# A change to a kernel

A Trainium2 kernel in raw Bass. Each change is traced through the code before it is run; then its result is given, and at the end why.

## The inputs

From the reference program:

~~~python
D_MODEL = 1024
BATCH = 1
SEQ = 256
DEPTH = 2
N_MIXERS = 2
N_MLSTM_LAYERS = (DEPTH + N_MIXERS - 1) // N_MIXERS
N_ATTN_LAYERS = DEPTH // N_MIXERS
MLSTM_HEADS = 4
MLSTM_QK_DIM = D_MODEL // (2 * MLSTM_HEADS)
MLSTM_V_DIM = D_MODEL // MLSTM_HEADS
MLSTM_CHUNK = 128
MLSTM_N_GATES = 4 * MLSTM_HEADS
MLSTM_IN_WIDTH = 2 * MLSTM_HEADS * MLSTM_QK_DIM + 2 * D_MODEL + MLSTM_N_GATES
FGATE_BIAS_LO = 3.0
FGATE_BIAS_HI = 6.0
ATTN_HEAD_DIM = 64
ATTN_Q_HEADS = D_MODEL // ATTN_HEAD_DIM
ATTN_KV_HEADS = 4
ATTN_GROUP = ATTN_Q_HEADS // ATTN_KV_HEADS
WINDOW = 128
ATTN_BLOCK = 128
ATTN_IN_WIDTH = (ATTN_Q_HEADS + 2 * ATTN_KV_HEADS) * ATTN_HEAD_DIM
ROPE_THETA = 10000.0
D_FF = -(-(8 * D_MODEL) // (3 * 256)) * 256
EPS = 1e-6
DEPTH_2 = 1
N_META = 16
BLOCK_Q = 128
RMS_EPS = 1e-6
MLA_HEADS = 16
MLA_Q_RANK = 256
MLA_KV_RANK = 128
MLA_NOPE_DIM = 64
MLA_ROPE_DIM = 32
MLA_V_DIM = 64
MLA_WIDTH = MLA_HEADS * MLA_V_DIM
FOX_HEADS = 16
FOX_HEAD_DIM = 64
def setup_inputs(seed=0):
    out = dict(first_inputs(seed))
    for name, value in second_inputs(seed + 1).items():
        if name != "x":
            out[name + "_2"] = value
    return out
def setup_inputs(seed=0):
    import zlib
    import numpy as np
    out = dict(_drawn_inputs(seed))
    spreads = {}
    factors = {'mlstm_norm_w': 3.129, 'attn_sink': 40.634, 'norm_ffn_w': 3.12}
    for name, (base, spread) in spreads.items():
        noise = np.random.default_rng([zlib.crc32(name.encode()), seed]).standard_normal(out[name].shape)
        drawn = base * np.exp(spread * noise) if base else spread * noise
        out[name] = __import__('jax').numpy.asarray(drawn.astype(out[name].dtype))
    for name, factor in factors.items():
        out[name] = (out[name] * factor).astype(out[name].dtype)
    return out
~~~

## The kernel

This version passes the check below. Parts that the changes do not touch are left out, as marked.

~~~python
from contextlib import ExitStack
import numpy as np
import concourse.bass as bass
from concourse import mybir
from concourse.alu_op_type import AluOpType as ALU
F32 = mybir.dt.float32
F32R = mybir.dt.float32r
I32 = mybir.dt.int32
ACT = mybir.ActivationFunctionType
AX = mybir.AxisListType.X
P = 128
R = 2
S = P * R
M = 16
L = M + S
D = 1024
KT = D // P
CH = 512
# ... lines 19 to 28 left out
C_AKV, C_AQ, C_AOUT = 19, 20, 22
C_C0, C_FK, C_FQ, C_FV, C_ZM, C_GA, C_BRM, C_ZF, C_GB, C_BRF, C_OUT = 35, 36, 38, 40, 42, 43, 46, 48, 49, 52, 54
# ... lines 31 to 81 left out
USE = acc_plan()
OUT_PARTS = ((0, slice(0, D)), (1, slice(0, CH)), (1, slice(CH, D)))
A_HALVES = {0: (C_AOUT, 0), 4: (C_AOUT, 1), 7: (C_AOUT + 1, 0)}
ST_TILES = {"m_out": 8, "f0": 8, "x1": 8, "a_out": 8, "f1": 8, "u": 8, "cqkv": 3, "o_mla": 8, "o_fox": 8, "mixed": 8}
LAST = {("fk", 3): C_FK, ("fk", 7): C_FK + 1, ("fq", 3): C_FQ, ("fq", 7): C_FQ + 1}
for _name, _c in (("mv", C_MV), ("mout", C_MOUT), ("aout", C_AOUT), ("zm", C_ZM), ("brm", C_BRM),
                  ("ga", C_GA), ("zf", C_ZF), ("brf", C_BRF), ("gb", C_GB), ("out", C_OUT)):
    for _j in range(2):
        LAST[(_name, _j, 1)] = _c + _j * STRIDE.get(_name, 1)
for _j in range(2):
    LAST[("fv", _j, 2)] = C_FV + _j
del LAST[("brf", 1, 1)]
HALVES = {0: [(C_FK + 2, 0), (C_FK + 2, 1)]}
for _n, _keys in enumerate(RIDERS):
    if LAST.get(_keys[-1], N_CHUNKS) + 2 < N_CHUNKS and _n + 1 < 2 * NH:
        _c = LAST[_keys[-1]] + 2
        _at = _n + (len(_keys) == 2)
        HALVES.setdefault(_at, []).append((_c, 0))
        HALVES.setdefault(_at + (_c != C_FK + 3), []).append((_c, 1))
# ... lines 101 to 110 left out
def two_blocks(nc, w_main, w_side, params, rows, c_l0, c_l1, c_b2, ident_d, x_d, x_t, meta_d, pos_d, out_d):
    ctx = ExitStack()
    with ctx:
        def sb(name, shape, dt=F32):
            return ctx.enter_context(nc.sbuf_tensor(name, shape, dt))
        def sem(name):
            return ctx.enter_context(nc.semaphore(name))
        bank = [ctx.enter_context(nc.psum_tensor(f"bank{i}", [P, 512], F32)) for i in range(8)]
        acc, tp = bank[0:2], bank[2:4]
        sc_bank, as_bank = (bank[4], bank[3]), (bank[2], bank[3], bank[4], bank[6])
        def tp_bank(n):
            return bank[2] if ST["o_mla"] <= n < ST["o_fox"] + FOX_EARLY else tp[n % 2]
# ... lines 123 to 125 left out
        s_raw = sb("s_raw", [P, 2, D])
        s_hi = sb("s_hi", [P, 2, D], F32R)
        s_lo = sb("s_lo", [P, 2, D], F32R)
        h = sb("h", [P, R, D])
# ... lines 130 to 150 left out
        y_hi = s_hi[:, :, :].rearrange("p a b -> p (a b)").rearrange("p (k t) -> p k t", k=KT)
        y_lo = s_lo[:, :, :].rearrange("p a b -> p (a b)").rearrange("p (k t) -> p k t", k=KT)
# ... lines 153 to 156 left out
        XN = ar(4224, R, D)
        xt = ar(0, KT, S)
        mqT, mkT, m_kn = ar(0, H0, S), ar(1024, H0, S), ar(2048, R, H0, DK)
        v_aug, o_gate = ar(6272, R, H0, VW), ar(8336, R, D)
# ... lines 161 to 176 left out
        cosT, sinT, a_o = ar(14720, S), ar(14976, S), ar(6272, R, D)
# ... lines 178 to 182 left out
        fkT, fqT, f_v, f_vm = ar(0, 8, L), ar(2176, 8, S), s_raw[:, :, :], ar(6272, D)
        kT, v_m, v_mm = ar(7296, NH, L), ar(11648, R, D), ar(13696, D)
        o_fox, y_mix = ar(7296, R, D), ar(9344, R, D)
# ... lines 186 to 188 left out
        meta_v = [v_mm[:, 0:CH], v_mm[:, CH:D], f_vm[:, 0:CH], f_vm[:, CH:D]]
# ... lines 190 to 193 left out
        out_sq = ar(11648, CH)
# ... lines 195 to 197 left out
        hm, um, m_tmp = ar(11904, D), ar(12928, D), ar(3328, KT, M)
        sq = ar(9840, D)
# ... lines 200 to 202 left out
        o_mla = XN
# ... lines 204 to 208 left out
        row_g = ar(6272, D)
        x_landed, w_first = [sem("x_landed0"), sem("x_landed1")], sem("w_first")
        q_hi_ok, q_lo_ok, r0_ok, r0_ps, gates_ps, mk_ps, mk_ok = (
            sem(n) for n in ("q_hi_ok", "q_lo_ok", "r0_ok", "r0_ps", "gates_ps", "mk_ps", "mk_ok"))
        par_landed, xt_landed = sem("par_landed"), [sem("xt_landed0"), sem("xt_landed1")]
        xt_hi, xt_lo = sem("xt_hi"), sem("xt_lo")
        w_landed = [sem("w_landed0"), sem("w_landed1")]
        w_hi_ok, w_lo_ok = sem("w_hi_ok"), sem("w_lo_ok")
        s_landed = [sem("s_landed0"), sem("s_landed1")]
        s_hi_ok, s_lo_ok, s_used = sem("s_hi_ok"), sem("s_lo_ok"), sem("s_used")
        acc_ready = [sem("acc_ready0"), sem("acc_ready1")]
        acc_free = [sem("acc_free0"), sem("acc_free1")]
        tp_ready, st_hi_ok, st_lo_ok = sem("tp_ready"), sem("st_hi_ok"), sem("st_lo_ok")
        xn_ready = sem("xn_ready")
        h_ready, h_half = sem("h_ready"), sem("h_half")
        av_ok = sem("av_ok")
        um_ok, um_ps, um_g, um_hi, um_lo, ru_ok, ru_ps, rrow_ok = (
            sem(n) for n in ("um_ok", "um_ps", "um_g", "um_hi", "um_lo", "ru_ok", "ru_ps", "rrow_ok"))
        hg_ok = sem("hg_ok")
        rs_ok, rb_ps = sem("rs_ok"), sem("rb_ps")
        ss_ok = sem("ss_ok")
        in_landed, meta_landed, c0_landed, c1_landed, c2_landed = (
            sem("in_landed"), sem("meta_landed"), sem("c0_landed"), sem("c1_landed"), sem("c2_landed"))
        pos_landed, rowg_landed = sem("pos_landed"), [sem("rowg_landed0"), sem("rowg_landed1")]
        silu_ok, g_tp, g_hi_ok, g_lo_ok = sem("silu_ok"), sem("g_tp"), sem("g_hi_ok"), sem("g_lo_ok")
        one_ok = sem("one_ok")
        out_landed = sem("out_landed")
# ... lines 236 to 238 left out
        gr_ok, fa_ok, fe_ok, rows_ok, hl_ok, mc_ps, mc_ok = (sem(n) for n in ("gr_ok", "fa_ok", "fe_ok", "rows_ok", "hl_ok", "mc_ps", "mc_ok"))
        kn_ps, kn_ok, bc_ps, t_ok, in_ps, ei_ok = (sem(n) for n in ("kn_ps", "kn_ok", "bc_ps", "t_ok", "in_ps", "ei_ok"))
        s0_ps, wt_ok, sd_ok, kw_ok, c_ps, c_ok, qi_ok = (sem(n) for n in ("s0_ps", "wt_ok", "sd_ok", "kw_ok", "c_ps", "c_ok", "qi_ok"))
        n_ps, rd_ok, hf_ok, n_done, hs_ok, va_ok = (sem(n) for n in ("n_ps", "rd_ok", "hf_ok", "n_done", "hs_ok", "va_ok"))
        og1_ok = sem("og1_ok")
        n_bank = (bank[6], bank[7], bank[4], bank[6])
        c_bank = (bank[5], bank[7])
        ang_ok, tab_ok, rot_ok, es_in, es_ok = (sem(n) for n in ("ang_ok", "tab_ok", "rot_ok", "es_in", "es_ok"))
        sc_ps, nm_ok, p_ok, pt_ps, pt_ok, ptm_ok, o_ps, o_ok = (
            sem(n) for n in ("sc_ps", "nm_ok", "p_ok", "pt_ps", "pt_ok", "ptm_ok", "o_ps", "o_ok"))
        k_ok, cum_ok = sem("k_ok"), sem("cum_ok")
        f_ps, f1_ok, f2_ok, ncum_ok, kpe_ps, kp_ok, kr_ps = (
            sem(n) for n in ("f_ps", "f1_ok", "f2_ok", "ncum_ok", "kpe_ps", "kp_ok", "kr_ps"))
# ... lines 252 to 258 stand in the diff
        @block.sync
        def _(sp):
            def main_half(c, g):
                dst = w_raw[:, g, :, :].rearrange("p k n -> p (k n)")
                sp.dma_start(dst, w_main[c, g]).then_inc(w_landed[g], 16)
            def main(c):
                for g in range(2):
# ... lines 266 to 300 left out
            for c, units in ((C_FK, (U_K, U_V)), (C_FK + 1, (U_Q, U_Q + 1)), (C_FQ, (U_Q + 2,)), (C_FQ + 1, (U_Q + 3,))):
# ... lines 302 to 304 left out
            with sp.Fori(C_FV, N_CHUNKS) as c:
                main(c)
            out_rows = out_d.rearrange("(r p) d -> p r d", p=P)
            for i, (r, part) in enumerate(OUT_PARTS):
                sp.wait_ge(z_ok, Z_GATED + i + 1)
                sp.dma_start(out_rows[:, r, part], XN[:, r, part]).then_inc(out_landed, 16)
            sp.wait_ge(out_landed, 16 * len(OUT_PARTS))
        @block.gpsimd
        def _(pool):
# ... lines 314 to 322 left out
            for hh in range(H0):
# ... lines 324 to 338 left out
                n = USE[("mo", hh // 2, hh % 2)]
                pool.wait_ge(acc_free[n % 2], n // 2 + 1)
# ... lines 341 to 343 left out
            pool.dma_start(hm[0:M, :], meta_d).then_inc(meta_landed, 16)
            pool.dma_start(a_mask, c_l1.rearrange("p (r s) -> p r s", r=R)).then_inc(c1_landed, 16)
            pool.dma_start(pos_i[:, :], pos_d.to_broadcast([P, S])).then_inc(pos_landed, 16)
            pool.wait_ge(h_ready, 3)
            pool.dma_start(b2c, c_b2[:, 0:L + S]).then_inc(c2_landed, 16)
            pool.dma_start(b2k, c_b2[:, L + S:]).then_inc(c2_landed, 16)
# ... lines 350 to 360 stand in the diff
                pe.matmul(out, ah, bh, start=first, stop=False)
                pe.matmul(out, ah, bl, start=False, stop=False)
                return pe.matmul(out, al, bh, start=False, stop=last)
            def acc_wait(key):
                n = USE[key]
                if n >= 2:
                    pe.wait_ge(acc_free[n % 2], n // 2)
                return acc[n % 2]
            def done(ins, key):
                ins.then_inc(acc_ready[USE[key] % 2], 1)
            def tok_cols(t):
                return slice(0, P) if t == 2 else slice(M + t * P, M + (t + 1) * P)
            def part_a(c, key, t, k0, k1, sh=x_hi, sl=x_lo, n0=0, n1=CH, moved=0):
                bank_ = acc_wait(key) if k0 == 0 else acc[USE[key] % 2]
# ... lines 375 to 384 left out
            def part_meta(c, key, k0, k1):
                bank_ = acc_wait(key) if k0 == 0 else acc[USE[key] % 2]
# ... lines 387 to 394 left out
            def part_b(c, key, b, t0, k0=0, k1=KT):
                bank_ = acc_wait(key) if k0 == 0 else acc[USE[key] % 2]
# ... lines 397 to 403 left out
            def evacuated(*keys):
                for key in keys:
                    pe.wait_ge(acc_free[USE[key] % 2], USE[key] // 2 + 1)
# ... lines 407 to 435 left out
            def xn(r, k):
                return XN[:, r, k * P:(k + 1) * P]
# ... lines 438 to 443 left out
            def halves_tile(c, key, b0, k, to=None):
                bank_ = to
                if to is None:
                    bank_ = acc_wait(key) if k == 0 else acc[USE[key] % 2]
# ... lines 448 to 467 left out
            for k0 in (0, KT // 2):
                for i in range(2):
# ... lines 470 to 473 left out
                    elif i == 0:
                        pe.wait_ge(r0_ok, 1)
                        pe.wait_ge(in_landed, 16)
                        for r in range(R):
                            turned = pe.transpose(bank[4][:, r * P:(r + 1) * P], stat[:, 24 + r:25 + r].to_broadcast([P, P]), ident[:, :])
                        turned.then_inc(r0_ps, 1)
# ... lines 480 to 559 left out
            def m_out_tiles(k):
                for r in range(R):
                    part_a(C_MOUT, ("mout", 0, r), r, k, k + 1, sh=y_hi, sl=y_lo, moved=M)
# ... lines 563 to 571 left out
            mixer_rest("mout", C_MOUT, "f0", y_hi, y_lo)
            def ffn(layer, mixer, next_st):
                name, c0, u0 = f"ffn{layer}", C_FFN[layer], U_DOWN[layer]
                n0 = USE[(name, 0, 0)]
                def up(f, j, transposes):
                    slot = (c0 + j) % 2
                    for r in range(R):
                        b_ = (n0 + r) % 2
                        pe.wait_ge(acc_free[b_], (n0 + r) // 2 + f)
                        for k in range(KT):
# ... lines 582 to 586 left out
                            ins = mm3(acc[b_][:, :], x_hi[:, k, cols], x_lo[:, k, cols],
                                      w_hi[:, slot, k, :], w_lo[:, slot, k, :], k == 0, k == KT - 1)
                        ins.then_inc(acc_ready[b_], 1)
                def turn(f):
                    for r in range(R):
                        pe.wait_ge(acc_free[(n0 + r) % 2], (n0 + r) // 2 + f + 1)
# ... lines 593 to 625 left out
                def first(k, r):
# ... lines 627 to 629 left out
                    ins = mm3(acc[(n0 + r) % 2][:, :], x_hi[:, k, cols], x_lo[:, k, cols],
# ... lines 631 to 633 left out
                for r in range(R):
                    pe.wait_ge(acc_free[(n0 + r) % 2], (n0 + r) // 2)
# ... lines 636 to 663 left out
            def a_value_tiles(k):
                bank_ = acc_wait(("av",)) if k == 0 else acc[USE[("av",)] % 2]
# ... lines 666 to 717 left out
            def a_out_turn(k):
# ... lines 719 to 722 left out
                to_stationary("a_out", lambda r, k: a_o[:, r, k * P:(k + 1) * P], None, 0, ks=(k,))
            def a_out_tiles(k):
                st_wait("a_out", k)
                for r in range(R):
                    part_a(C_AOUT, ("aout", 0, r), r, k, k + 1, sh=y_hi, sl=y_lo, moved=M)
# ... lines 728 to 759 left out
            mixer_rest("aout", C_AOUT, "f1", y_hi, y_lo)
# ... lines 761 to 770 left out
            part_b(C_FK, ("fk", 0), 0, 0)
# ... lines 772 to 779 left out
            part_b(C_FK, ("fk", 1), 1, 0)
            pe.wait_ge(kp_ok, 1)
            pe.matmul(bank[6][:, 0:L], k_sum[0:64, :], kp[0:64, :], start=True, stop=True).then_inc(kr_ps, 1)
            part_b(C_FK, ("fk", 2), 2, 0)
# ... lines 784 to 787 left out
            part_b(C_FK, ("fk", 3), 3, 0, 0, KT // 2)
            cqkv_turn(2)
            part_b(C_FK, ("fk", 3), 3, 0, KT // 2, KT)
# ... lines 791 to 816 left out
            def mla_query(n):
                if n < 3:
                    b = acc_wait(("uq", n))
                else:
                    b = bank[2]
                    if n > 3:
                        pe.wait_ge(uq_ok, n - 3)
# ... lines 824 to 833 left out
                else:
                    ins.then_inc(uq_ps, 1)
# ... lines 836 to 871 left out
            def meta_turn(g):
                pe.wait_ge(mp_ok, GROUP * (g + 1))
                if g == 0:
                    pe.wait_ge(uq_ok, GROUP + 1)
                pe.wait_ge(st_lo_ok, (ST["o_mla"], ST["o_mla"] + 4, ST["o_mla"] + 8, ST["o_fox"] + FOX_EARLY)[g])
# ... lines 877 to 885 left out
            def spread(key):
                i = list(SPREADS.values()).index(key)
                pe.wait_ge(uq_ok, list(SPREADS)[i] + 1)
# ... lines 889 to 896 left out
            def rider(key, half):
                kind = key[0]
                if kind in ("fk", "fq"):
                    b = key[1]
                    c = (C_FK if kind == "fk" else C_FQ) + b // 4
                    part_b(c, key, b % 4, 0 if kind == "fk" else M)
                    return
                c = {"fv": C_FV, "zm": C_ZM, "brm": C_BRM, "ga": C_GA, "zf": C_ZF, "brf": C_BRF, "gb": C_GB,
                     "out": C_OUT}[kind] + key[1] * STRIDE.get(kind, 1)
                if kind == "fv" and key[2] == 0:
                    pe.wait_ge(xm_ok, 1)
                    part_meta(c, key, 4 * half, 4 * half + 4)
                    return
                t = key[2] - 1 if kind == "fv" else key[2]
                y = kind in ("brm", "brf")
                part_a(c, key, t, 4 * half, 4 * half + 4, sh=y_hi if y else x_hi, sl=y_lo if y else x_lo,
                       moved=M if y else 0)
            def riders(keys, half):
                if len(keys) == 2:
                    rider(keys[half], 0)
                elif keys:
                    rider(keys[0], half)
            def head_scores(n):
                if n < 3:
                    evacuated(("uq", n))
                else:
                    pe.wait_ge(uq_ok, n - 2)
# ... lines 924 to 934 left out
            def o_fox_turn(k):
                to_stationary("o_fox", lambda r, k: o_fox[:, r, k * P:(k + 1) * P], z_ok, 10, ks=(k,))
# ... lines 937 to 991 left out
            def o_fox_rows(r, k):
                return o_fox[:, r, k * P:(k + 1) * P]
            def mixed_rows(r, k):
                return y_mix[:, r, k * P:(k + 1) * P]
            y_tiles("o_fox", o_fox_rows, {FOX_EARLY: 12}, C_BRF, [("brf", 0, r) for r in range(R)], y_hi, y_lo, M, FOX_EARLY)
            for half in range(2):
                rider(("brf", 1, 0), half)
            to_stationary("mixed", mixed_rows, z_ok, 14, ks=range(2))
            for half in range(2):
                rider(("brf", 1, 1), half)
            y_tiles("mixed", mixed_rows, {4: 16}, C_OUT, [("out", 0, r) for r in range(R)], x_hi, x_lo, 0, 2)
            for r in range(R):
                for half in range(2):
                    rider(("out", 1, r), half)
        @block.scalar
        def _(act):
            def split_main(c, slot):
                for g in range(2):
                    act.wait_ge(w_landed[g], 16 * c + 16)
                    act.activation(w_hi[:, slot, 4 * g:4 * g + 4, :], w_raw[:, g, :, :], ACT.Copy).then_inc(w_hi_ok, 1)
            def split_side(u, after=None):
                act.wait_ge(s_landed[u % 2], 16 * (u // 2 + 1))
                if after is not None:
                    act.wait_ge(acc_ready[USE[after] % 2], USE[after] // 2 + 1)
                act.activation(s_hi[:, u % 2, :], s_raw[:, u % 2, :], ACT.Copy).then_inc(s_hi_ok, 1)
            def acc_in(key):
                n = USE[key]
                act.wait_ge(acc_ready[n % 2], n // 2 + 1)
                return acc[n % 2]
            def freed(ins, key):
                ins.then_inc(acc_free[USE[key] % 2], 1)
                if key in LAST and [key] not in RIDERS and LAST[key] + 2 < N_CHUNKS:
                    split_main(LAST[key] + 2, LAST[key] % 2)
            def carry(out, key, width=CH, scale=1.0, rows=P):
                b = acc_in(key)
                freed(act.activation(out, b[0:rows, 0:width], ACT.Copy, scale=scale), key)
            def meta_in(out, rest, key, width):
                b = acc_in(key)
                act.activation(rest[0:M, 0:width], b[2 * M:3 * M, 0:width], ACT.Copy)
                act.activation(out, b[0:M, 0:width], ACT.Copy).then_inc(acc_free[USE[key] % 2], 1)
# ... lines 1032 to 1040 left out
            def sums(name, src, after, value, scratch=XN):
                act.wait_ge(after, value)
                for r in range(R):
                    ins = act.activation(scratch[:, r, :], src[:, r, :], ACT.Square, accum_out=stat[:, r:r + 1])
                ins.then_inc(ss_ok, 1)
# ... lines 1046 to 1055 left out
            def split_half(c, slot, g):
                act.wait_ge(w_landed[g], 16 * c + 16)
                act.activation(w_hi[:, slot, 4 * g:4 * g + 4, :], w_raw[:, g, :, :], ACT.Copy).then_inc(w_hi_ok, 1)
            act.wait_ge(one_ok, 1)
            act.activation(stat[:, 30:31], stat[:, 30:31], ACT.Square)
            act.wait_ge(par_landed, 16)
            for k in range(KT):
# ... lines 1063 to 1072 left out
                if k in (5, 6):
                    r = k - 5
                    act.wait_ge(x_landed[r], 16)
                    ins = act.activation(XN[:, r, :], h[:, r, :], ACT.Square, accum_out=stat[:, r:r + 1])
                    if r:
                        ins.then_inc(ss_ok, 1)
            split_side(0)
            split_half(1, 1, 0)
            split_half(1, 1, 1)
# ... lines 1082 to 1085 left out
            acc_in(("mq", 1))
# ... lines 1087 to 1094 left out
            for c in range(2):
                for r in range(R):
# ... lines 1097 to 1100 left out
                    else:
                        key = ("mv", c, r)
                        act.activation(v_aug[:, r, 2 * c:2 * c + 2, 0:DV], acc_in(key)[:, :], ACT.Copy,
                                       scale=stat[:, 24 + r:25 + r]).then_inc(acc_free[USE[key] % 2], 1)
# ... lines 1105 to 1107 left out
            def squares(hh):
                act.wait_ge(n_done, 2 * hh + 2)
                for r in range(R):
                    ins = act.activation(m_sq[:, 4 * r + hh, :], XN[:, r, hh * DV:(hh + 1) * DV], ACT.Square,
                                         accum_out=stat[:, 4 * (hh // 2) + 2 * r + hh % 2:4 * (hh // 2) + 2 * r + hh % 2 + 1])
                if hh % 2:
                    ins.then_inc(ss_ok, 1)
            def gate_in_0(hh):
                key = ("mo", hh // 2, hh % 2)
                b = acc_in(key)
                freed(act.activation(o_gate[:, hh % 2, hh // 2 * CH:(hh // 2 + 1) * CH], b[:, :], ACT.Tanh,
                                     scale=half_0[:, hh % 2:hh % 2 + 1]), key)
            m2_tile = lambda k: y_hi[:, k, :]
            for hh in range(H0):
# ... lines 1122 to 1133 left out
                split_half(C_MO + 1 + hh // 2, 1 - hh // 2, hh % 2)
# ... lines 1135 to 1141 left out
                for r in range(R):
                    n = 4 * hh + 2 * r
                    act.wait_ge(rd_ok, 2 * hh + r + 1)
                    act.activation(XN[:, r, hh * DV:(hh + 1) * DV], n_bank[2 * r][:, 0:DV], ACT.Copy,
# ... lines 1146 to 1150 left out
            def mixer_out(name, c, ffn_st, gain):
                acc_in((name, 0, 1))
# ... lines 1153 to 1158 left out
                def square(r):
                    return act.activation(XN[:, r, :], h[:, r, :], ACT.Square, accum_out=stat[:, r:r + 1])
                tile(0, 1)
                acc_in((name, 1, 1))
# ... lines 1163 to 1168 left out
                square(1).then_inc(ss_ok, 1)
# ... lines 1170 to 1175 left out
                split_half(c + 3, slot, 1)
            mixer_out("mout", C_MOUT, "f0", "norm_ffn0")
            def ffn(layer, after):
                c0, u0, n0 = C_FFN[layer], U_DOWN[layer], USE[(f"ffn{layer}", 0, 0)]
                def gate(f):
                    for r in range(R):
                        act.wait_ge(acc_ready[(n0 + r) % 2], (n0 + r) // 2 + f + 1)
                        act.activation(ffn_nat[:, 0, r, :], acc[(n0 + r) % 2][:, 0:256], ACT.Silu,
                                       scale=stat[:, 24 + r:25 + r]).then_inc(silu_ok, 1)
                def turned(f, hi=ffh):
                    act.wait_ge(g_tp, FB * layer + f + 1)
                    act.activation(hi, bank[2][:, :].rearrange("p (k t) -> p k t", k=2), ACT.Copy).then_inc(g_hi_ok, 1)
                def block_(f, j, last=False, first=False):
                    if not first:
                        turned(f - 1)
# ... lines 1191 to 1193 left out
                    for s in range(2):
                        slot = (u0 + s) % 2
                        hi = s_hi[:, slot, :]
                        if last and s:
                            turned(f, last_gh)
# ... lines 1199 to 1207 left out
                turned(0)
                split_main(c0 + 2, c0 % 2)
                block_(1, 1, first=True)
                if layer == 0:
                    act.wait_ge(meta_landed, 16)
                    act.activation(um[0:M, :], hm[0:M, :], ACT.Square, accum_out=stat[0:M, 0:1]).then_inc(ss_ok, 1)
# ... lines 1214 to 1223 left out
                for g in range(2):
                    split_half(c0 + FB + 1, c0 % 2, g)
# ... lines 1226 to 1236 left out
            acc_in(("ak",))
            for g in range(2):
                split_half(C_AQ + 1, (C_AQ + 1) % 2, g)
# ... lines 1240 to 1259 left out
            for n in range(NH):
# ... lines 1261 to 1263 left out
                act.activation(a_pt[:, n % 2, :, :], bank[5][:, :].rearrange("p (a b) -> p a b", a=4), ACT.Copy).then_inc(pt_ok, 1)
                if n + NG - 1 < NH:
                    a_exps(n + NG - 1)
                if n in A_HALVES:
                    c, g = A_HALVES[n]
                    split_half(c, c % 2, g)
# ... lines 1270 to 1277 stand in the diff
            def u_():
                def square(row, col):
                    act.drain()
                    return act.activation(sq, row, ACT.Square, accum_out=stat[:, col:col + 1])
                gains = lambda k: gain_u[:, k:k + 1]
                split_st("u", x_tile(x_hi), gains, ks=range(4))
                act.wait_ge(h_ready, 4)
                square(h[:, 0, :], 0)
                split_st("u", x_tile(x_hi), gains, ks=(4,))
                square(h[:, 1, :], 1).then_inc(ss_ok, 1)
# ... lines 1288 to 1291 left out
                square(XN[:, 0, :], 2)
                split_st("u", x_tile(x_hi), gains, ks=(7,))
                square(XN[:, 1, :], 3).then_inc(ss_ok, 1)
# ... lines 1295 to 1301 left out
            for i in range(3):
                act.activation(cqn[:, i, 0:256], cn[:, i, 0:256], ACT.Square, accum_out=stat[:, i:i + 1])
                ins = act.activation(cqn[:, i, 256:384], cn[:, i, 256:384], ACT.Square, accum_out=stat[:, 3 + i:4 + i])
            ins.then_inc(ss_ok, 1)
            act.activation(stat[:, 31:32], stat[:, 31:32], ACT.Exp, scale=0.0)
            split_main(C_FK + 1, (C_FK + 1) % 2)
# ... lines 1308 to 1312 left out
            for p in range(0, 8, 2):
                if p % 4 < 2:
                    b = acc_in(("uk", p))
# ... lines 1316 to 1347 left out
            def gate_in(key):
                b = acc_in(key)
# ... lines 1350 to 1358 left out
                out = y_mix if key[0] == "ga" else XN
                freed(act.activation(out[:, key[2], key[1] * CH:(key[1] + 1) * CH], b[:, :], ACT.Tanh,
                                     scale=half_u[:, key[2]:key[2] + 1]), key)
            def turn_halves(n):
                for c, g in HALVES.get(n, ()):
                    split_half(c, c % 2, g)
            def rider(key):
                kind = key[0]
                if kind in ("fk", "fq"):
                    if key in LAST:
                        acc_in(key)
                elif kind == "fv":
                    if key[1:] == (0, 0):
                        act.wait_ge(s_lo_ok, N_UNITS)
                    cols = slice(key[1] * CH, (key[1] + 1) * CH)
                    if key[2] == 0:
                        meta_in(f_vm[0:M, cols], fv_rest, key, CH)
                    else:
                        carry(f_v[:, key[2] - 1, cols], key, scale=scale_u[:, key[2] - 1:key[2]])
                elif kind in ("brm", "brf"):
                    if key in LAST and LAST[key] + 2 < N_CHUNKS:
                        acc_in(key)
                        if [key] not in RIDERS:
                            split_main(LAST[key] + 2, LAST[key] % 2)
                elif kind == "out":
                    carry(o_fox[:, key[2], key[1] * CH:(key[1] + 1) * CH], key)
                else:
                    gate_in(key)
# ... lines 1387 to 1400 left out
            for n in range(2 * NH):
# ... lines 1402 to 1404 left out
                if len(keys) == 2:
                    rider(keys[0])
                if n == 2 * NH - 1:
                    meta_turned(GROUP_ENDS[n])
                if n in MLA_TURNS:
                    split_st("o_mla", lambda k: y_hi[:, k, :], ks=MLA_TURNS[n])
                if n in FOX_TURNS:
                    split_st("o_fox", lambda k: y_hi[:, k, :], ks=FOX_TURNS[n])
# ... lines 1413 to 1416 left out
                if keys:
                    rider(keys[-1])
                turn_halves(n)
                if n in (1, 5):
                    act.wait_ge(uq_ps, n // 4 * 4 + 1)
# ... lines 1422 to 1424 left out
            for g in range(2):
                split_half(C_BRF + 1, (C_BRF + 1) % 2, g)
            split_st("o_fox", lambda k: y_hi[:, k, :], ks=range(4, KT))
            for i, key in enumerate(TAIL_KEYS):
                if i == len(TAIL_KEYS) - 1:
                    split_st("mixed", x_tile(x_hi), lambda k: 0.5, ks=(0, 1))
                rider(key)
            acc_in(TAIL_KEYS[-1])
# ... lines 1433 to 1444 stand in the diff
                for g in range(2):
                    dve.wait_ge(w_hi_ok, 2 * c + g + 1)
                    dve.tensor_tensor(w_lo[:, slot, 4 * g:4 * g + 4, :], w_raw[:, g, :, :],
                                      w_hi[:, slot, 4 * g:4 * g + 4, :], ALU.subtract).then_inc(w_lo_ok, 1)
            def rest_side(u):
                dve.wait_ge(s_hi_ok, u + 1)
# ... lines 1451 to 1454 left out
            def acc_in(key):
                n = USE[key]
                dve.wait_ge(acc_ready[n % 2], n // 2 + 1)
                return acc[n % 2]
            def rest_st(name, hi, lo, scale=None, a=M, ks=None):
                for k in range(ST_TILES[name]) if ks is None else ks:
                    n = ST[name] + k
                    dve.wait_ge(st_hi_ok, n + 1)
                    src = tp_bank(n)[:, a:L]
                    if scale is None:
                        ins = dve.tensor_tensor(lo(k), src, hi(k), ALU.subtract)
                    else:
                        ins = dve.scalar_tensor_tensor(out=lo(k), in0=src, scalar=scale(k), in1=hi(k),
                                                       op0=ALU.mult, op1=ALU.subtract)
                    ins.then_inc(st_lo_ok, 1)
            def rstd_steps(name, parts, rows=P, first=0, out=24):
                i, n = RMS[name], sum(w for w, _ in parts)
                dve.wait_ge(ss_ok, i + 1)
# ... lines 1473 to 1500 left out
            def rest_both(name, scale, c, slot, first=0, second=True, hi=None, lo=None):
                for k in range(first, KT):
                    rest_st(name, hi or x_tile(x_hi), lo or x_tile(x_lo), scale, ks=(k,))
# ... lines 1504 to 1510 left out
            def scaled_rows(src):
                for r in range(R):
                    ins = dve.tensor_scalar(XN[:, r, :], src[:, r, :], root_col(r), None, ALU.mult)
                return ins
            def rest_half(c, slot, g):
                dve.wait_ge(w_hi_ok, 2 * c + g + 1)
                dve.tensor_tensor(w_lo[:, slot, 4 * g:4 * g + 4, :], w_raw[:, g, :, :],
                                  w_hi[:, slot, 4 * g:4 * g + 4, :], ALU.subtract).then_inc(w_lo_ok, 1)
# ... lines 1519 to 1529 left out
            rest_half(1, 1, 0)
            rstd("x0", [(R, D)])
# ... lines 1532 to 1540 left out
            rest_half(1, 1, 1)
            for i in range(2):
                n = USE[("mq", i)]
                scaled_pair(mqT[:, 2 * i:2 * i + 2, :], acc_in(("mq", i)), DK ** -0.5, acc_free[n % 2])
# ... lines 1545 to 1585 left out
            rest_half(3, 1, 0)
            dve.drain()
            dve.tensor_scalar(rn, rm, -1.0, None, ALU.mult)
            rest_half(3, 1, 1)
# ... lines 1590 to 1610 left out
            def gated(pair):
                dve.wait_ge(og1_ok, 2 * pair + 2)
                for hh in (2 * pair, 2 * pair + 1):
                    for r in range(R):
                        xs = XN[:, r, hh * DV:(hh + 1) * DV]
# ... lines 1616 to 1619 left out
            m2_tiles = dict(hi=lambda k: y_hi[:, k, :], lo=lambda k: y_lo[:, k, :])
            def m_out_rest(ks):
                rest_st("m_out", scale=lambda k: pcol("mlstm_norm", k), ks=ks, **m2_tiles)
            dve.wait_ge(c0_landed, 16)
            dve.wait_ge(mc_ok, 1)
            for hh in range(H0):
# ... lines 1626 to 1643 left out
                if hh < H0 - 2:
                    rest_half(C_MO + 1, 1, hh)
                elif hh == H0 - 1:
                    rest_half(C_MO + 2, 0, 0)
                dve.drain()
                for r in range(R):
                    for d in range(2):
# ... lines 1651 to 1662 left out
                        else:
# ... lines 1664 to 1668 left out
                            xs = XN[:, r, hh * DV:(hh + 1) * DV]
# ... lines 1670 to 1681 left out
            def mixer_out(name, ch, ffn_st, gain):
                for c in range(2):
                    for r in range(R):
                        key = (name, c, r)
                        if (c, r) == (1, 1):
                            rest_st(ffn_st, x_tile(x_hi), x_tile(x_lo), lambda k: pcol(gain, k), ks=range(2))
                        b = acc_in(key)
                        hs = h[:, r, c * CH:(c + 1) * CH]
                        dve.tensor_tensor(hs, hs, b[:, :], ALU.add).then_inc(acc_free[USE[key] % 2], 1)
# ... lines 1691 to 1694 left out
                tile = lambda *ks: rest_st(ffn_st, x_tile(x_hi), x_tile(x_lo), lambda k: pcol(gain, k), ks=ks)
                slot, steps = (ch + 1) % 2, rstd_steps(ffn_st, [(R, D)])
# ... lines 1697 to 1737 left out
            def meta_rows():
                rstd("meta", [(1, D)], rows=M, out=28)
                dve.tensor_scalar(um[0:M, :], hm[0:M, :], stat[0:M, 28:29], None, ALU.mult).then_inc(um_ok, 1)
            def ffn(layer, first_tiles, after):
                c0, u0, n0 = C_FFN[layer], U_DOWN[layer], USE[(f"ffn{layer}", 0, 0)]
                def product(f, between=None):
                    for r in range(R):
                        if r and between is not None:
                            between()
                        b_ = (n0 + r) % 2
                        dve.wait_ge(silu_ok, 2 * FB * layer + 2 * f + r + 1)
                        dve.scalar_tensor_tensor(out=ffn_nat[:, 1, r, :], in0=acc[b_][:, 256:512], scalar=root_col(r),
                                                 in1=ffn_nat[:, 0, r, :], op0=ALU.mult, op1=ALU.mult).then_inc(acc_free[b_], 1)
                def turned(f, hi=ffh, lo=ffl):
# ... lines 1752 to 1754 left out
                def block_(f, j, last=False, first=False, between=None):
                    if not first:
                        turned(f - 1)
                    product(f, between)
                    if not last:
                        rest_main(c0 + f + 2, (c0 + j) % 2)
                    for s in range(2):
                        slot = (u0 + s) % 2
                        hi, lo = s_hi[:, slot, :], s_lo[:, slot, :]
                        if last and s:
                            turned(f, last_gh, last_gl)
# ... lines 1766 to 1772 left out
                turned(0)
                rest_main(c0 + 2, c0 % 2)
                block_(1, 1, first=True)
                block_(2, 2, between=angles if layer == 0 else None)
# ... lines 1777 to 1779 left out
                block_(FB - 2, 1, between=meta_rows if layer == 0 else None)
                block_(FB - 1, 2, last=True)
                rest_half(c0 + FB + 1, c0 % 2, 0)
# ... lines 1783 to 1795 left out
            def rotated(key, out):
                b = acc_in(key)
# ... lines 1798 to 1800 left out
                dve.tensor_tensor(a_sin, both, sin2, ALU.mult).then_inc(acc_free[USE[key] % 2], 1)
# ... lines 1802 to 1805 left out
            def x1_tiles(ks):
                rest_st("x1", x_tile(x_hi), x_tile(x_lo), lambda k: pcol("norm_mix1", k), ks=ks)
            def x1():
                x1_tiles((2, 3))
                rest_half(C_AQ, C_AQ % 2, 1)
                x1_tiles(range(4, KT))
                rstd("x1", [(R, D)])
# ... lines 1813 to 1820 left out
                n = USE[("av",)]
                dve.wait_ge(acc_free[n % 2], n // 2 + 1)
# ... lines 1823 to 1827 left out
            for g in range(2):
                rest_half(C_AQ + 1, (C_AQ + 1) % 2, g)
# ... lines 1830 to 1882 left out
            for j in range(NG):
                if j:
                    group_attended(j - 1)
                if j < NG - 1:
                    group_masked(j + 1)
                if j < 2:
                    rest_half(C_AOUT, C_AOUT % 2, j)
# ... lines 1890 to 1900 stand in the diff
                              g.rearrange("p (k t) -> p k t", t=1).to_broadcast([P, KT, M]), ALU.mult).then_inc(um_g, 1)
            dve.tensor_tensor(gain_u, g, pcol("norm_final", 0, KT), ALU.mult)
            dve.wait_ge(um_hi, 1)
            dve.tensor_tensor(x_lo[:, :, 0:M], m_tmp, x_hi[:, :, 0:M], ALU.subtract).then_inc(um_lo, 1)
            mixer_out("aout", C_AOUT, "f1", "norm_ffn1")
            def u_tiles(ks):
                rest_st("u", x_tile(x_hi), x_tile(x_lo), lambda k: gain_u[:, k:k + 1], ks=ks)
            def u_():
                u_tiles((2, 3))
                dve.wait_ge(rowg_landed[0], 16)
                for r in range(R):
# ... lines 1912 to 1920 stand in the diff
                dve.drain()
                dve.wait_ge(ss_ok, RMS["u"] + 1)
                dve.tensor_tensor(stat[:, 2:4], stat[:, 2:4], half_u, ALU.mult)
                dve.drain()
                rstd("u", [(R, D)], first=2)
# ... lines 1926 to 1931 stand in the diff
            dve.wait_ge(ru_ps, 1)
            dve.tensor_copy(r_row[:, M:L], bank[6][:, 0:S])
            dve.drain()
            def keys_scaled(b):
                bk = acc_in(("fk", b))
                dve.tensor_tensor(fkT[:, b, :], bk[:, 0:L], r_row, ALU.mult).then_inc(acc_free[USE[("fk", b)] % 2], 1)
            def queries_scaled(b):
                bk = acc_in(("fq", b))
                dve.scalar_tensor_tensor(out=fqT[:, b, :], in0=bk[:, 0:S], scalar=HD ** -0.5, in1=r_row[:, M:L],
                                         op0=ALU.mult, op1=ALU.mult).then_inc(acc_free[USE[("fq", b)] % 2], 1)
# ... lines 1942 to 1951 left out
            rest_half(C_FK + 1, (C_FK + 1) % 2, 0)
            keys_scaled(2)
            rest_st("cqkv", x_tile(cst_h, 0), x_tile(cst_l, 0), lambda k: pcol("q_norm", k), a=0)
# ... lines 1955 to 1960 left out
            for p in range(1, 8, 2):
                if p % 4 < 2:
                    b = acc_in(("uk", p))
# ... lines 1964 to 1968 left out
                ins.then_inc(acc_free[USE[("uk", p)] % 2] if p % 4 < 2 else uk_dve, 1)
            rest_side(U_Q)
            rest_half(C_FK + 1, (C_FK + 1) % 2, 1)
# ... lines 1972 to 1981 left out
            def query(n):
                if n < 3:
                    b, free = acc_in(("uq", n)), acc_free[USE[("uq", n)] % 2]
                else:
                    dve.wait_ge(uq_ps, n - 2)
                    b, free = bank[2], uq_ok
# ... lines 1988 to 1995 left out
            def gate(key):
# ... lines 1997 to 2004 left out
                if key in ZN:
                    i, z = ZN[key], acc[USE[key] % 2]
                    t = z_t[:, i % 2, :]
                    dve.wait_ge(th_ok, i + 1)
                    out = (o_mla if key[0] == "zm" else o_fox)[:, r, cols]
                    dve.scalar_tensor_tensor(out=t, in0=t, scalar=1.0, in1=z[:, :], op0=ALU.add,
                                             op1=ALU.mult).then_inc(acc_free[USE[key] % 2], 1)
# ... lines 2012 to 2016 left out
                b, y = acc_in(key), y_mix[:, r, cols]
                g = y if key[0] == "brm" else XN[:, r, cols]
                gate_key = ("ga" if key[0] == "brm" else "gb", c, r)
                dve.wait_ge(acc_free[USE[gate_key] % 2], USE[gate_key] // 2 + 1)
                ins = dve.scalar_tensor_tensor(out=g, in0=g, scalar=1.0, in1=b[:, :], op0=ALU.add, op1=ALU.mult)
                ins.then_inc(acc_free[USE[key] % 2], 1)
# ... lines 2023 to 2039 left out
            def group_out(g):
# ... lines 2041 to 2043 left out
                for r in range(R):
                    ins = dve.tensor_tensor((o_mla if g < 2 else o_fox)[:, r, cols].rearrange("p (a e) -> p a e", a=GROUP),
# ... lines 2046 to 2061 left out
            for r in range(R):
                dve.tensor_scalar(h[:, r, :], XN[:, r, :], fin_u[:, r:r + 1], None, ALU.mult)
# ... lines 2064 to 2069 left out
            for n in range(2 * NH):
# ... lines 2071 to 2086 left out
                if n + 2 < NH or n in FOX_PAIRS:
                    head_masked(n + 2)
                if n in SPREADS:
                    spread(SPREADS[n])
                turned = ()
                if n in MLA_TURNS:
# ... lines 2093 to 2104 stand in the diff
                    take[keys[1][0]](keys[1][1])
# ... lines 2106 to 2111 stand in the diff
            group_out(2 * NH // GROUP - 1)
            for r in range(R):
                out = o_fox[:, r, CH:D]
                dve.scalar_tensor_tensor(out=out, in0=z_t[:, r, :], scalar=half_u[:, r:r + 1], in1=out, op0=ALU.mult,
                                         op1=ALU.mult).then_inc(z_ok, 1)
            rest_half(C_BRF + 1, (C_BRF + 1) % 2, 0)
            rest_st("o_fox", lambda k: y_hi[:, k, :], lambda k: y_lo[:, k, :], ks=range(4, KT))
            rest_half(C_BRF + 1, (C_BRF + 1) % 2, 1)
            for i, key in enumerate(TAIL_KEYS):
                if i == len(TAIL_KEYS) - 1:
                    rest_st("mixed", x_tile(x_hi), x_tile(x_lo), lambda k: 0.5, ks=(0, 1))
                gate(key)
# ... lines 2124 to 2135 stand in the diff
                    dve.drain()
                    dve.scalar_tensor_tensor(out=y if step < 2 else root_col(0), in0=t, scalar=1.5, in1=y, op0=ALU.add, op1=ALU.mult)
                dve.drain()
            for c in range(2):
                half = slice(c * CH, (c + 1) * CH)
                for r in range(R):
                    if c == 0:
                        n = USE[("out", c, r)]
                        dve.wait_ge(acc_free[n % 2], n // 2 + 1)
                        dve.tensor_tensor(XN[:, r, half], o_fox[:, r, half], row_g[:, half], ALU.mult)
                        continue
# ... lines 2147 to 2154 stand in the diff
                                                     in1=h[:, r, part], op0=ALU.mult, op1=ALU.add).then_inc(z_ok, 1)
def k_tiles(w):
    return w.reshape(-1, P, w.shape[1]).transpose(1, 0, 2)
def main_chunks(i):
    def cols(w, idx=None):
        w = w if idx is None else w[:, idx]
        n = w.shape[1]
        for a in range(0, n, CH):
            part = w[:, a:a + CH]
            if part.shape[1] < CH:
                part = np.concatenate([part, np.zeros((D, CH - part.shape[1]), part.dtype)], 1)
# ... lines 2166 to 2195 left out
def side_units(i):
    g = i["mlstm_w_in"][0][:, 3072:]
    gates = np.zeros((D, P), g.dtype)
    for q in range(4):
        gates[:, 32 * q:32 * q + H0] = g[:, q * H0:(q + 1) * H0]
    units = [k_tiles(gates).reshape(P, D)]
    for j in range(2):
        units += list(i["ffn_w_out"][j].reshape(2 * FB, P, D))
    kv = i["w_ukv_2"][0].reshape(P, NH, 2, HD)
    units += [kv[:, :, 0].reshape(P, D), kv[:, :, 1].reshape(P, D)]
# ... lines 2206 to 2209 left out
    for j in range(4):
        units.append(k_tiles(q[:, 4 * j:4 * j + 4].reshape(256, CH)).reshape(P, D))
# ... lines 2212 to 2250 left out
def kernel(**inputs):
# ... lines 2252 to 2255 left out
    rows = np.stack([np.broadcast_to(i["norm_final_w"], (P, D)), np.broadcast_to(i["post_norm_g_2"][0], (P, D))])
# ... lines 2257 to 2265 left out
    out = nc.dram_tensor("out_dram", (S, D), F32, kind="ExternalOutput").ap()
    two_blocks(nc, *aps, out)
    r = run_bass_kernel_spmd(nc, [arrays], core_ids=[0])
    return r.results[0]["out_dram"].reshape(1, S, D)
~~~

## The check

Each version is built for the chip and then run in the instruction-level simulator with its race detector on. The run must end, and the outputs must be finite and agree with the reference within bounds. A version can fail by a data race, a semaphore race, a deadlock, NaN or inf, wrong values, a read of memory that it has not written, or a refusal by the build. The simulator fills memory that was never written with NaN and refuses most reads of bytes that still belong to an earlier tile.

## Change 1, to the kernel above

~~~diff
--- before.py
+++ after.py
@@ -252,7 +252,7 @@
         th_ok, z_ok, meta_part, xm_ok = sem("th_ok"), sem("z_ok"), sem("meta_part"), sem("xm_ok")
         vm_ok, uk_ps, uk_act, uk_dve = sem("vm_ok"), sem("uk_ps"), sem("uk_act"), sem("uk_dve")
         mp_ok, og_ps, og_ok, rep_ok, vu_ok = sem("mp_ok"), sem("og_ps"), sem("og_ok"), sem("rep_ok"), sem("vu_ok")
-        uq_ps, uq_ok, pm_ok = sem("uq_ps"), sem("uq_ok"), sem("pm_ok")
+        uq_ps, uq_ok = sem("uq_ps"), sem("uq_ok")
         sp_ps, sp_ok, mt_ps, mt_ok = sem("sp_ps"), sem("sp_ok"), sem("mt_ps"), sem("mt_ok")
         uk_bank = {2: bank[5], 3: bank[7]}
         A1, A2, A3 = 0, NH, 2 * NH
@@ -350,11 +350,6 @@
             pool.dma_start(row_g, rows[0]).then_inc(rowg_landed[0], 16)
             pool.wait_ge(og_ok, 4)
             pool.dma_start(row_g, rows[1]).then_inc(rowg_landed[1], 16)
-            pool.wait_ge(rowg_landed[1], 16)
-            for r in range(R):
-                n = USE[("out", 1, r)]
-                pool.wait_ge(acc_free[n % 2], n // 2 + 1)
-                pool.tensor_tensor(XN[:, r, CH:D], o_fox[:, r, CH:D], row_g[:, CH:D], ALU.mult).then_inc(pm_ok, 1)
         @block.tensor
         def _(pe):
             def mm3(out, ah, al, bh, bl, first, last):
@@ -1270,8 +1265,7 @@
                 if n >= NH - NG:
                     i = n - (NH - NG)
                     split_st("a_out", lambda k: y_hi[:, k, :], ks=(2 * i, 2 * i + 1))
-                    if i == 1:
-                        split_half(C_AOUT + 1, (C_AOUT + 1) % 2, 1)
+            split_half(C_AOUT + 1, (C_AOUT + 1) % 2, 1)
             act.wait_ge(um_g, 1)
             act.activation(x_hi[:, :, 0:M], m_tmp, ACT.Copy).then_inc(um_hi, 1)
             mixer_out("aout", C_AOUT, "f1", "norm_ffn1")
@@ -1433,12 +1427,13 @@
             split_both("mixed", lambda k: 0.5, C_OUT + 1, (C_OUT + 1) % 2, first=2)
             for c in range(2):
                 for r in range(R):
+                    if c == 0:
+                        rider(("out", c, r))
                     act.drain()
-                    ins = act.activation(out_sq, acc_in(("out", c, r))[:, :], ACT.Square,
+                    ins = act.activation(out_sq, acc_in(("out", c, r))[:, :] if c else o_fox[:, r, 0:CH], ACT.Square,
                                          accum_out=stat[:, 2 + 2 * r + c:3 + 2 * r + c])
                     if c == 1:
                         ins.then_inc(ss_ok, 1)
-                    rider(("out", c, r))
         @block.vector
         def _(dve):
             def rest_main(c, slot):
@@ -1890,11 +1885,10 @@
                     rotated(("aq", 2 + j), aqT[:, 2 + j, :, :])
                 elif j == 2:
                     rest_half(C_AOUT + 1, (C_AOUT + 1) % 2, 0)
-            rest_st("a_out", lambda k: y_hi[:, k, :], lambda k: y_lo[:, k, :], ks=range(4))
-            rest_half(C_AOUT + 1, (C_AOUT + 1) % 2, 1)
-            rest_st("a_out", lambda k: y_hi[:, k, :], lambda k: y_lo[:, k, :], ks=(4, 5))
+            rest_st("a_out", lambda k: y_hi[:, k, :], lambda k: y_lo[:, k, :], ks=range(6))
             group_attended(NG - 1)
             rest_st("a_out", lambda k: y_hi[:, k, :], lambda k: y_lo[:, k, :], ks=(6, 7))
+            rest_half(C_AOUT + 1, (C_AOUT + 1) % 2, 1)
             dve.wait_ge(um_ps, 1)
             g = pcol("pre_norm", 0, KT)
             dve.tensor_tensor(m_tmp, bank[6][:, 0:KT * M].rearrange("p (k t) -> p k t", k=KT),
@@ -1912,9 +1906,7 @@
                     dve.tensor_tensor(XN[:, r, :], h[:, r, :], row_g, ALU.mult).then_inc(hg_ok, 1)
                     u_tiles((4 + r,))
                 next_sides(1, (0,))
-                u_tiles((6,))
-                rest_half(C_FK, C_FK % 2, 1)
-                u_tiles((7,))
+                u_tiles((6, 7))
                 rstd("fin", [(R, D)])
                 dve.tensor_copy(fin_u, stat[:, 24:26])
                 dve.tensor_tensor(half_u, stat[:, 24:26], stat[:, 24:26], ALU.mult)
@@ -1926,6 +1918,7 @@
                 dve.tensor_tensor(scale_u, fin_u, stat[:, 24:26], ALU.mult)
                 dve.drain()
                 dve.tensor_scalar(half_u, scale_u, 0.5, None, ALU.mult).then_inc(ru_ok, 1)
+                rest_half(C_FK, C_FK % 2, 1)
                 next_sides(1, (1,))
             ffn(1, u_tiles, u_)
             dve.memset(r_row[:, 0:M], 1.0)
@@ -2093,12 +2086,11 @@
                     turned = [("o_mla", k) for k in MLA_TURNS[n]]
                 if n in FOX_TURNS:
                     turned = [("o_fox", k) for k in FOX_TURNS[n]]
-                for name, k in turned[0:1]:
+                for name, k in turned:
                     rest_st(name, lambda k: y_hi[:, k, :], lambda k: y_lo[:, k, :], ks=(k,))
                 for c, g in HALVES.get(n - 1, ()):
-                    rest_half(c, c % 2, g)
-                for name, k in turned[1:]:
-                    rest_st(name, lambda k: y_hi[:, k, :], lambda k: y_lo[:, k, :], ks=(k,))
+                    if (c, g) != (C_FV, 1):
+                        rest_half(c, c % 2, g)
                 if n and n % GROUP == 0:
                     group_out(n // GROUP - 1)
                 if len(keys) == 2:
@@ -2106,6 +2098,8 @@
                 elif keys:
                     gate(keys[-1])
                     after_key(keys[-1])
+                if (C_FV, 1) in HALVES.get(n, ()):
+                    rest_half(C_FV, C_FV % 2, 1)
                 if n in (1, 5):
                     rest_side(U_Q + 2 + n // 4)
             head_root(2 * NH - 1)
@@ -2124,12 +2118,13 @@
                 after_key(key)
             rest_both("mixed", lambda k: 0.5, C_OUT + 1, (C_OUT + 1) % 2, first=2)
             dve.wait_ge(rowg_landed[1], 16)
-            def row_root():
+            def row_root(between):
                 x, y, t = stat[:, 8:9], stat[:, 16:17], stat[:, 0:1]
                 dve.tensor_scalar(x, t, 1.0 / D, EPS, ALU.mult, ALU.add)
                 dve.drain()
                 dve.tensor_scalar(y.bitcast(I32), x.bitcast(I32), -0.5, float(0x5F3759DF), ALU.mult, ALU.add)
                 dve.tensor_scalar(x, x, -0.5, None, ALU.mult)
+                between()
                 for step in range(3):
                     dve.drain()
                     dve.scalar_tensor_tensor(out=t, in0=y, scalar=y, in1=x, op0=ALU.mult, op1=ALU.mult)
@@ -2147,8 +2142,7 @@
                     dve.wait_ge(ss_ok, RMS[f"post{r}"] + 1)
                     dve.tensor_tensor(stat[:, 0:1], stat[:, 2 + 2 * r:3 + 2 * r], stat[:, 3 + 2 * r:4 + 2 * r], ALU.add)
                     dve.drain()
-                    row_root()
-                    dve.wait_ge(pm_ok, r + 1)
+                    row_root(lambda: dve.tensor_tensor(XN[:, r, half], acc[USE[("out", c, r)] % 2][:, :], row_g[:, half], ALU.mult))
                     for rr, part in OUT_PARTS:
                         if rr == r:
                             dve.scalar_tensor_tensor(out=XN[:, r, part], in0=XN[:, r, part], scalar=root_col(0),
~~~

### Trace

1. Hunks in order.
- `pm_ok` leaves the semaphore list.
- Pool loses its wait on `rowg_landed[1]`, its two `acc_free` waits and its two products into `XN[:, r, CH:D]`.
- ACT: `split_half(C_AOUT + 1, ..., 1)` moves from `i == 1` to after the head loop (`w_hi`, `w_hi_ok`).
- ACT tail: for c = 0 the carry precedes the Square, which then reads `o_fox`; for c = 1 the Square reads the accumulator and no carry follows (`o_fox`, `acc_free`, `out_sq`, `stat`).
- DVE: `rest_half(C_AOUT + 1, ..., 1)` moves behind `a_out` tiles 6 and 7 (`w_lo`, `w_lo_ok`).
- DVE `u_`: `rest_half(C_FK, ..., 1)` moves from between tiles 6 and 7 to behind `ru_ok`.
- DVE head loop: all turned tiles precede the halves; `(C_FV, 1)` is done one iteration earlier.
- DVE tail: `row_root(between)` issues the product of the accumulator and `row_g`; the wait on `pm_ok` goes.

2. Removed semaphore. The printed uses of `pm_ok` were the Pool increment and `dve.wait_ge(pm_ok, r + 1)`; both go. Pool's other waits concerned only its product. The DVE keeps `dve.wait_ge(rowg_landed[1], 16)`, so the second `row_g` load has landed before either DVE product. No wait is orphaned in the printed lines.

3. ACT tail, trip c = 0, r = 0. `rider(("out", 0, 0))` calls `carry`, which waits on `acc_ready`, writes `o_fox[:, 0, 0:512]` and increments `acc_free`. Then `act.drain()`, then Square reads `o_fox[:, r, 0:CH]`. Is that a same-engine read after write? It is, and the drain stands between the two instructions. The DVE reads the same `o_fox` half after its `acc_free` wait; two reads do not conflict. r = 1 repeats this on row block 1, and the drain also orders the two writes of `out_sq`.

4. ACT tail, c = 1. `acc_in(("out", 1, r))` waits for the matmul group, then Square writes `stat[:, 3 + 2 * r]` and increments `ss_ok`. The count stays at one per r. The c = 0 sums in columns 2 and 4 were written before the drains that precede these Squares, so the `ss_ok` wait covers both columns. There is now no `acc_free` increment for `("out", 1, r)`. Who needs it? PE ends with `rider(("out", 1, r), half)`, so no later accumulator reuse waits for it, and the Pool wait is gone. The frees that PE needs before writing out(1,0) and out(1,1) are earlier keys', including the c = 0 carries. The `freed` side effect, a split of chunk `LAST[key] + 2`, is absent too; for these keys it would be chunk 57, and the `Fori` ends at `N_CHUNKS`. `acc_plan` and the value of `N_CHUNKS` are left out, but the last key of `OUT` at `C_OUT + 1` was already guarded by `LAST[key] + 2 < N_CHUNKS`, and no consumer of a later chunk is printed.

5. DVE product in the tail. `dve.wait_ge(ss_ok, RMS[f"post{r}"] + 1)` follows ACT's Square of that very accumulator, which followed `acc_ready`. So the bank is complete and ACT is finished with it when the DVE reads. Can PE or ACT touch that bank at the same time? The Trainium skill says any two of TensorE, ScalarE and VectorE on one bank and quadrant collide, two reads included. For r = 0, PE and ACT may be on out(1,1). The four out groups are the last ones issued and alternate through `n % 2`, so the other row block sits in the other bank. For r = 1 nobody else is active on an accumulator. The collision suspicion closes with `acc[USE[key] % 2]` and the `ss_ok` wait.

6. Operands: one PSUM input [128, 512] fp32, one SBUF input `row_g[:, 512:1024]`, SBUF output. One PSUM tensor is the VectorE limit, so it is legal. `half` is bound in the loop and the lambda runs at once with c = 1. The writes go to `XN[:, r, CH:D]`; `row_g` (6272 to 7296) follows `XN` (4224 to 6272) without overlap. The last earlier readers of `XN[:, r, CH:D]` are the DVE gates of the tail keys, earlier on the same queue with drains between. `OUT_PARTS` for r = 0 ships row block 0 while r = 1 writes row block 1: disjoint bytes.

7. Is the product visible to the final `scalar_tensor_tensor`? `between()` comes before `for step in range(3)`, whose first act is `dve.drain()`, and more drains follow. The instructions beside it touch `stat` columns 8 and 16 only. The read after write closes. The value is the same product as before, without the copy through `o_fox`.

8. `C_AOUT + 1`, half 1. With halves at n = 0, 4 and 7 and tiles `(2 * i, 2 * i + 1)`, NG is 4 and the old place was n = 13, the new one after n = 15. No other `split_half` lies between them in the printed lines, so `w_hi_ok` counts keep their order. DVE takes tiles 0 to 5, then `group_attended(3)`, tiles 6 and 7, then the half. Does DVE wait for ACT work that waits for DVE? ACT's tiles 6 and 7 need PE transposes of group 3, which `group_attended(NG - 1)` supplies before `rest_st` asks for them. `a_out_tiles` uses chunk `C_AOUT` only; chunk 23 comes in `mixer_rest`, afterwards. Both later writes are further from the old readers of that slot. Part of PE's code there is left out; nothing printed makes a turn depend on chunk 23.

9. `C_FK`, half 1. DVE now finishes tiles 6 and 7, both roots and `ru_ok` first. Could PE hold back tile 7 until that half exists? The printed uses of `C_FK` begin at `part_b(C_FK, ("fk", 0), 0, 0)`, after the block that ends with `f1`, `ffn(1)` and the turns; `u` tiles feed chunk 35 first. The roots need ACT squares, which need `hg_ok`, incremented earlier on DVE. `w_lo_ok` order is kept, since only `next_sides` lies beside it. The `stat` reads happen no later than before relative to ACT. Lines 761-770 are left out; the printed order gives no cycle.

10. Head loop. HALVES[0] holds chunk 38. For ("fq", 3), `_c` is 40: half 0 at some n = a, half 1 at a + 1. Formerly DVE took (40, 1) in iteration a + 2; now it takes it in a + 1, after taking (40, 0) from `HALVES.get(n - 1)`. The exclusion `(c, g) != (C_FV, 1)` stops a second pass, so each half is done once and in order. ACT's `turn_halves(n)` follows `rider(keys[-1])`, which for fq only waits on `acc_ready`. DVE has already taken its keys of iteration n, so it withholds no accumulator while waiting on `w_hi_ok`. The load of (40, 1) needs chunk 39's rests, from an earlier iteration. ACT splits the half before its side unit at n = 5; DVE keeps the same order.

11. Turned tiles before halves: can PE be stuck on a half of `HALVES[n - 1]` before turning the second tile? For three-rider and two-rider chunks, half 1 of chunk c + 2 is rested two iterations after the last rider of c, while chunk c + 1 still occupies that rider. So PE's first use falls in a later iteration. The tight case is the paired fq riders ahead of fv, and that is exactly `(C_FV, 1)`, now rested earlier. `RIDERS` and the turn tables are left out, so the margin is reckoned, not read. A middle trip with zm shows one iteration to spare.

12. Weighing. The riskiest new access is the DVE read of the output accumulator without an `acc_free` handshake; it closes with the `ss_ok` wait after ACT's Square, and the result is drained before use. The remaining risk is a cycle in unprinted PE order around the moved halves, for which no printed line gives a path. The forecast is a pass.

Verdict before the run: it passes the check (chance of passing: 85 in 100).

### Result

The version passed the check. It also gave the right result on a Trainium2 chip.

## Why change 1 passed

A near version failed with a data race:

~~~text
PsumBankConflict: PSUM bank conflict (core 0): Activation READ(bank0) and the earlier DVE READ(bank0) both use PSUM bank 0, partitions 0-31, and nothing orders them: the earlier instruction is DVE instruction #1052 and engine Activation is only synchronized with DVE instructions through #1049.
Prior Instruction I-8589 : DVE TensorTensor wait:S[acc_ready0]>=66 out=[dt.float32@arena_set+4224:[[17232, 128], [1, 512]]] in=[dt.float32@bank0_set:[[512, 128], [1, 512]], dt.float32@arena_set+6272:[[17232, 128], [1, 512]]] op=AluOpType.mult  update:S[acc_free0]++1
[cut]
~~~

From that version to this one (the hunks that bear on the fault; 2 others are left out):

~~~diff
--- before.py
+++ after.py
@@ -1429,8 +1428,11 @@
             for c in range(2):
                 for r in range(R):
+                    if c == 0:
+                        rider(("out", c, r))
                     act.drain()
-                    ins = act.activation(out_sq, acc_in(("out", c, r))[:, :], ACT.Square,
+                    ins = act.activation(out_sq, acc_in(("out", c, r))[:, :] if c else o_fox[:, r, 0:CH], ACT.Square,
                                          accum_out=stat[:, 2 + 2 * r + c:3 + 2 * r + c])
-                    ins.then_inc(ss_ok if c else sq_ok, 1)
+                    if c == 1:
+                        ins.then_inc(ss_ok, 1)
         @block.vector
         def _(dve):
@@ -2117,5 +2119,5 @@
             rest_both("mixed", lambda k: 0.5, C_OUT + 1, (C_OUT + 1) % 2, first=2)
             dve.wait_ge(rowg_landed[1], 16)
-            def row_root():
+            def row_root(between):
                 x, y, t = stat[:, 8:9], stat[:, 16:17], stat[:, 0:1]
                 dve.tensor_scalar(x, t, 1.0 / D, EPS, ALU.mult, ALU.add)
@@ -2123,4 +2125,5 @@
                 dve.tensor_scalar(y.bitcast(I32), x.bitcast(I32), -0.5, float(0x5F3759DF), ALU.mult, ALU.add)
                 dve.tensor_scalar(x, x, -0.5, None, ALU.mult)
+                between()
                 for step in range(3):
                     dve.drain()
@@ -2132,12 +2135,13 @@
                 half = slice(c * CH, (c + 1) * CH)
                 for r in range(R):
-                    key = ("out", c, r)
-                    dve.tensor_tensor(XN[:, r, half], acc_in(key)[:, :], row_g[:, half], ALU.mult).then_inc(acc_free[USE[key] % 2], 1)
                     if c == 0:
+                        n = USE[("out", c, r)]
+                        dve.wait_ge(acc_free[n % 2], n // 2 + 1)
+                        dve.tensor_tensor(XN[:, r, half], o_fox[:, r, half], row_g[:, half], ALU.mult)
                         continue
                     dve.wait_ge(ss_ok, RMS[f"post{r}"] + 1)
                     dve.tensor_tensor(stat[:, 0:1], stat[:, 2 + 2 * r:3 + 2 * r], stat[:, 3 + 2 * r:4 + 2 * r], ALU.add)
                     dve.drain()
-                    row_root()
+                    row_root(lambda: dve.tensor_tensor(XN[:, r, half], acc[USE[("out", c, r)] % 2][:, :], row_g[:, half], ALU.mult))
                     for rr, part in OUT_PARTS:
                         if rr == r:
~~~

The easiest place to break was the tail, where ACT's Square and the DVE's product both want the same `out` accumulator bank. The skill page on PSUM says that two engines on one bank and quadrant collide, reads against reads included, so each pair needs an order.

In this version ACT alone reads the c = 0 banks: the carry copies to `o_fox`, the Square reads `o_fox` after `act.drain()`, and the DVE multiplies from `o_fox` behind `dve.wait_ge(acc_free[n % 2], n // 2 + 1)`. For c = 1 both engines read the bank, but the DVE's product sits inside `row_root`, behind `dve.wait_ge(ss_ok, RMS[f"post{r}"] + 1)`, which ACT's Square of that bank increments.

The near version let the DVE multiply straight from `acc_in(key)`, waiting only for `acc_ready`, while ACT squared the same bank behind the same wait. The message shows exactly this: the DVE `TensorTensor` on bank0, waiting on `acc_ready0` >= 66, and an Activation read of bank0, with Activation synchronized with the DVE only through #1049 while that DVE instruction is #1052. The output offset 4224, the first row block's first half of `XN`, likely makes it `("out", 0, 0)`. Its `sq_ok`, which ACT's c = 0 Squares increment, did not order the two readers; its waiter is not printed.

The trace in hindsight. Step 5 decided it, with steps 3 and 4: it asked about two readers of one bank and closed on the `ss_ok` wait. Steps 9, 10 and 11 rested on left-out lines (`RIDERS`, the turn tables, PE's order); step 11 says its margin was "reckoned, not read". The pass settles in the simulator that the moved halves make no cycle and that dropping the c = 1 `acc_free` increments strands no wait; the chip run gave the right result too.

To carry over. When a change lets a second engine read a PSUM accumulator directly, check that a semaphore orders the two readers with each other: a shared wait on the producing matmul does not, and the PSUM skill page counts read against read as a collision.
